# A change to a kernel

A Trainium2 kernel in raw Bass. Each change is traced through the code before it is run; then its result is given, and at the end why.

## The inputs

From the reference program:

~~~python
D_MODEL = 1024
BATCH = 1
SEQ = 512
DEPTH = 1
MLA_HEADS = 8
MLA_NOPE = 64
MLA_ROPE = 32
MLA_V = 64
MLA_QK = MLA_NOPE + MLA_ROPE
MLA_Q_RANK = 384
MLA_KV_RANK = 256
ROPE_THETA = 10000.0
NSA_HEADS = 8
NSA_KV_HEADS = 2
NSA_GROUP = NSA_HEADS // NSA_KV_HEADS
NSA_HEAD_DIM = 64
N_BRANCH = 3
CMP_BLOCK = 32
CMP_STRIDE = 16
CMP_HIDDEN = 128
SEL_BLOCK = 64
SEL_TOP_N = 16
WINDOW = 512
FORCE_SCORE = 1e4
REL_BUCKETS = 32
REL_MAX_DIST = 128
D_FF = 4 * D_MODEL
Q_BLOCK = 128
SEL_Q_BLOCK = 64
EPS = 1e-6
MLA_OUT = MLA_HEADS * MLA_V
NSA_OUT = NSA_HEADS * NSA_HEAD_DIM
MIX_WIDTH = MLA_OUT + NSA_OUT
IN_SPLIT_SIZES = (MLA_Q_RANK, MLA_KV_RANK, MLA_ROPE, NSA_HEADS * NSA_HEAD_DIM,
                  2 * N_BRANCH * NSA_KV_HEADS * NSA_HEAD_DIM, N_BRANCH * NSA_HEADS)
D_IN = sum(IN_SPLIT_SIZES)
kernel_name = "hymba_mla_nsa_hybrid_block"
_drawn_inputs = setup_inputs
def setup_inputs(seed: int = 0) -> dict:
    key = jax.random.key(seed)
    ks = jax.random.split(key, 21)
    L = DEPTH
    def nrm(k, shape, scale):
        return jax.random.normal(k, shape, jnp.float32) * scale
    def gain(k, shape):
        return 1.0 + 0.01 * jax.random.normal(k, shape, jnp.float32)
    return {
        "x": nrm(ks[0], (BATCH, SEQ, D_MODEL), 1.0),
        "ln1_g": gain(ks[1], (L, D_MODEL)),
        "w_in": nrm(ks[2], (L, D_MODEL, D_IN), D_MODEL ** -0.5),
        "mla_cq_norm_g": gain(ks[3], (L, MLA_Q_RANK)),
        "mla_ckv_norm_g": gain(ks[4], (L, MLA_KV_RANK)),
        "mla_w_uq": nrm(ks[5], (L, MLA_Q_RANK, MLA_HEADS * MLA_QK), MLA_Q_RANK ** -0.5),
        "mla_w_ukv": nrm(ks[6], (L, MLA_KV_RANK, MLA_HEADS * (MLA_NOPE + MLA_V)), MLA_KV_RANK ** -0.5),
        "mla_q_gain": gain(ks[7], (L, MLA_QK)),
        "mla_k_gain": gain(ks[8], (L, MLA_QK)),
        "nsa_q_gain": gain(ks[9], (L, NSA_HEAD_DIM)),
        "nsa_k_gain": gain(ks[10], (L, N_BRANCH, NSA_HEAD_DIM)),
        "nsa_cmp_pe": nrm(ks[11], (L, 2, CMP_BLOCK, NSA_HEAD_DIM), 0.1),
        "nsa_cmp_w1": nrm(ks[12], (L, 2, CMP_BLOCK * NSA_HEAD_DIM, CMP_HIDDEN), (CMP_BLOCK * NSA_HEAD_DIM) ** -0.5),
        "nsa_cmp_w2": nrm(ks[13], (L, 2, CMP_HIDDEN, NSA_HEAD_DIM), CMP_HIDDEN ** -0.5),
        "rel_bias": nrm(ks[14], (REL_BUCKETS, NSA_HEADS), 0.5),
        "grp_norm_mla": gain(ks[15], (L, MLA_OUT)),
        "grp_norm_nsa": gain(ks[16], (L, NSA_OUT)),
        "w_o": nrm(ks[17], (L, MIX_WIDTH, D_MODEL), MIX_WIDTH ** -0.5),
        "ln2_g": gain(ks[18], (L, D_MODEL)),
        "w_up": nrm(ks[19], (L, D_MODEL, D_FF), D_MODEL ** -0.5),
        "w_down": nrm(ks[20], (L, D_FF, D_MODEL), D_FF ** -0.5),
    }
def setup_inputs(seed=0):
    import zlib
    import numpy as np
    out = dict(_drawn_inputs(seed))
    spreads = {}
    factors = {'ln1_g': 4.749,
     'mla_cq_norm_g': 8.0,
     'mla_ckv_norm_g': 7.623,
     'mla_q_gain': 8.0,
     'mla_k_gain': 8.0,
     'nsa_q_gain': 8.0,
     'nsa_k_gain': 8.0,
     'grp_norm_mla': 8.0,
     'grp_norm_nsa': 8.0,
     'ln2_g': 7.643}
    for name, (base, spread) in spreads.items():
        noise = np.random.default_rng([zlib.crc32(name.encode()), seed]).standard_normal(out[name].shape)
        drawn = base * np.exp(spread * noise) if base else spread * noise
        out[name] = __import__('jax').numpy.asarray(drawn.astype(out[name].dtype))
    for name, factor in factors.items():
        out[name] = (out[name] * factor).astype(out[name].dtype)
    return out
~~~

## The kernel

This version passes the check below. Parts that the changes do not touch are left out, as marked.

~~~python
from contextlib import ExitStack
import concourse.bass as bass
import numpy as np
from concourse import mybir
F32 = mybir.dt.float32
F32R = mybir.dt.float32r
ALU = mybir.AluOpType
ACT = mybir.ActivationFunctionType
AX = mybir.AxisListType
P = 128
D_MODEL, SEQ, D_FF = 1024, 512, 4096
NT = SEQ // P
KD = D_MODEL // P
HEADS = 8
NOPE, ROPE, QK, VD = 64, 32, 96, 64
Q_RANK, KV_RANK = 384, 256
HD = 64
# ... lines 18 to 20 left out
BUCKETS, MAX_DIST = 32, 128
# ... lines 22 to 25 left out
IN_BLOCKS = {
# ... lines 27 to 32 left out
BLOCK_COLS = {b: sum(n for _, n in cols) for b, cols in IN_BLOCKS.items()}
# ... lines 34 to 49 left out
    for half in range(2):
# ... lines 51 to 56 left out
SPLIT_AT = {n: m for m, n in enumerate(n for n, p in enumerate(PIECES) if p[3])}
SPLITS = list(SPLIT_AT)
NEAR = 640
FAR = SEQ + SEQ - CMP_STRIDE
FAR_LEAST = CMP_STRIDE * (NC - 1) + CMP_BLOCK - 1
VEC = NEAR + FAR
# ... lines 63 to 66 left out
    def mark(self, key=0):
        self.count += self.step
        self.known[self.name, key] = self.count
        return self.sem, self.step
    def at(self, key=0):
        return self.sem, self.known.get((self.name, key), self.step)
# ... lines 73 to 78 left out
QK_ROWS = [(b, t) for b in ("uq", "ukv") for t in range(NT)]
# ... lines 80 to 105 left out
def last_user(piece):
# ... lines 107 to 112 left out
        return (*what, i)
    if what[0] == "down":
# ... lines 115 to 124 stand in the diff
        SPLIT_AT_UNIT.setdefault(N_MLA + 58, []).append(_n)
    elif _g in (("nq", NT - 1), ("nkv", NT - 1)):
        SPLIT_AT_UNIT.setdefault(1 + unit_of(ROWS.index(_g), PIECES[SPLITS[_m]][1]), []).append(_n)
    elif _g in _early:
        SPLIT_AFTER.setdefault(DENSE[DENSE.index(_g) - 1], []).append(_n)
# ... lines 130 to 134 left out
for _name, _n in (("ident", P), ("mask", SEQ), ("rope", NT * 64), ("g_q", QK), ("g_k", QK), ("g_nq", HD), ("g_nk", 3 * HD),
                  ("pe", 2 * CMP_BLOCK // 2), ("w2", 2 * HD), ("rel", HEADS)):
    if _name == "rel":
        CONST_LOADED = _at
    CONST_AT[_name] = (_at, _n)
    _at += _n
CONST_COLS = _at
def build(nc, a, out, known):
    with ExitStack() as ctx:
        base = (nc.sbuf_base + 63) // 64 * 64
        top = [base]
        def place(name, cols, dt=F32, at=None, parts=P):
            off = top[0] if at is None else at
            if at is None:
                top[0] += cols * 4
            assert off + cols * 4 <= nc.sbuf_usable_end, (name, off)
            return nc.alloc_sbuf_tensor_at(name, [parts, cols], dt, offset=off)[:, :]
# ... lines 152 to 159 left out
        act_hi = place("act_hi", KD * SEQ, F32R).rearrange("p (k s) -> p k s", k=KD)
        act_lo = place("act_lo", KD * SEQ, F32R).rearrange("p (k s) -> p k s", k=KD)
        r_mla = top[0]
# ... lines 163 to 182 left out
        square = place("square", 512)
# ... lines 184 to 186 left out
        consts = place("consts", CONST_COLS)
        kr = place("kr", NT * ROPE).rearrange("p (t n) -> p t n", t=NT)
        gates = place("gates", NT * 24).rearrange("p (t n) -> p t n", t=NT)
        stats = place("stats", 384)
# ... lines 191 to 197 stand in the diff
        onehot = place("onehot", VEC, at=r_mk + 2560, parts=33)
        bias_vec = place("bias_vec", VEC, at=r_mk + 2560 + VEC * 4, parts=8)
        c_hi = place("c_hi", 5 * SEQ, F32R, at=r_bias).rearrange("p (k s) -> p k s", k=5)
        c_lo = place("c_lo", 5 * SEQ, F32R, at=r_bias + 5 * SEQ * 4).rearrange("p (k s) -> p k s", k=5)
        ln_row = place("ln_row", 2 * D_MODEL, at=r_work).rearrange("p (b n) -> p b n", b=2)
        ln_sq = place("ln_sq", D_MODEL, at=r_work + 8192)
        ln2_row = place("ln2_row", 2 * D_MODEL, at=r_mk).rearrange("p (b n) -> p b n", b=2)
# ... lines 205 to 219 left out
        gain_ln2 = place("gain_ln2", D_MODEL, at=r_nk)
# ... lines 221 to 229 left out
        def const(name, parts=P):
            at, n = CONST_AT[name]
            return consts[0:parts, at:at + n]
# ... lines 233 to 235 left out
        def stat(n):
            stat_at[0] += n
            assert stat_at[0] <= 384
            return stats[:, stat_at[0] - n:stat_at[0]]
        ss_ln, rs_ln = stat(NT), stat(NT)
        ss_c, rs_c, ss_kr = stat(2 * NT), stat(2 * NT), stat(NT)
        ss_row, rs_row = stat(16), stat(16)
        neg_max = stat(8 * 2)
        den, rden = stat(8 * 4), stat(8 * 4)
# ... lines 245 to 250 stand in the diff
        x_in = [signal(f"x_in{t}", 16) for t in range(NT)]
        raw_in = [signal(f"raw_in{s}", 16) for s in range(RAW)]
        ident_in = signal("ident_in", 16)
        consts_in, gain1_in, gainc_in = signal("consts_in", 16), signal("gain1_in", 16), signal("gainc_in", 16)
        onehot_in, vec_out = signal("onehot_in", 16), signal("vec_out", 16)
# ... lines 256 to 259 left out
        dense_done, turned = signal("dense_done"), signal("turned")
        scores, half_scored, mixed = signal("scores"), signal("half_scored"), signal("mixed")
        pair_hi, pair_lo = signal("pair_hi"), signal("pair_lo")
        squares, copied, turn_hi = signal("squares"), signal("copied"), signal("turn_hi")
        probs, relu_done, a_hi_done = signal("probs"), signal("relu_done"), signal("a_hi_done")
        act_pt, exp_small = signal("act_pt"), signal("exp_small")
        summed, scaled, turn_lo = signal("summed"), signal("scaled"), signal("turn_lo")
        lows, dve_pt, o_used = signal("lows"), signal("dve_pt"), signal("o_used")
        mixed_last = signal("mixed_last")
        dve_step, x2_done, sq_done, a_lo_done = signal("dve_step"), signal("x2_done"), signal("sq_done"), signal("a_lo_done")
        y_done = signal("y_done")
        rsqrt_done, pool_step, roped = signal("rsqrt_done"), signal("pool_step"), signal("roped")
        o_summed, mix_done = signal("o_summed"), signal("mix_done")
        vec_dram = nc.dram_tensor("bias_by_distance", [HEADS, VEC], F32, kind="Internal").ap()
        def bank_of(kind, key):
            return known.get(("bank", kind, key), 0)
# ... lines 276 to 280 left out
        def used_by(n):
            what, i, _, _ = PIECES[n]
            last = {"uq": Q_RANK // P, "ukv": KV_RANK // P, "wo": 2}.get(what, 4)
            if what[0] == "up":
                return dense_done.at((*what, i))
            if what[0] == "down":
                return mixed.at((*what, NT - 1)) if i == UP_HALF // 2 - 1 else piece_used.at(n)
            if i % last < last - 1:
                return piece_used.at(n)
# ... lines 290 to 295 stand in the diff
            return tiles[:, :, ::-1]
        block = ctx.enter_context(nc.Block())
        @block.sync
# ... lines 299 to 312 stand in the diff
                    sp.dma_start(out[t * P:(t + 1) * P, c * 512:(c + 1) * 512],
                                 x[:, t, c * 512:(c + 1) * 512]).then_inc(*y_out.mark((t, c)))
            sp.wait_ge(*y_out.at((NT - 1, 1)))
        @block.gpsimd
        def _(pool):
            pool.memset(half_neg, -0.5).then_inc(*pool_step.mark("half"))
# ... lines 319 to 325 stand in the diff
                n = in_.shape[1]
                pool.tensor_tensor(out_, in_, half_neg[0:in_.shape[0], 0:n], ALU.pow).then_inc(*rsqrt_done.mark(key))
            pool.wait_ge(*pool_step.at("half"))
# ... lines 329 to 334 stand in the diff
            pool.wait_ge(*pool_step.at("gq"))
            for name, tab in (("g_q", tab_q), ("g_k", tab_k)):
                g = const(name)
                for n, lo, hi in ((0, 0, NOPE), (NOPE, NOPE, QK), (QK, NOPE + 16, QK), (QK + 16, NOPE, NOPE + 16)):
                    w = hi - lo
                    gain = g[:, lo:hi].unsqueeze(1).to_broadcast([P, NT, w])
                    if n == 0:
                        ins = pool.tensor_scalar(tab[:, :, 0:w], gain, 1.0, 1.0, ALU.mult, ALU.mult)
# ... lines 343 to 350 stand in the diff
                    rsqrt((b, t), rs_c[:, c * NT + t:c * NT + t + 1], ss_c[:, c * NT + t:c * NT + t + 1], width)
            def head_rsqrt(name, t):
# ... lines 353 to 355 left out
                if name == "ukv":
                    pool.tensor_scalar(ss, ss, ss_kr[:, t:t + 1], 1.0, ALU.add, ALU.mult).then_inc(*pool_step.mark(("kr", t)))
                    pool.wait_ge(*pool_step.at(("kr", t)))
                rsqrt((name, t), rs, ss, QK)
            def rotate(name, t):
# ... lines 361 to 365 left out
                if i:
                    pool.wait_ge(*roped.at(QK_ROWS[i - 1]))
                pool.wait_ge(*scaled.at((name, t)))
                for lo, src in ((0, NOPE + 16), (16, NOPE)):
                    sin = tab[:, t, QK + lo:QK + lo + 16].unsqueeze(1).to_broadcast([P, HEADS, 16])
                    ins = pool.tensor_tensor(tmp[:, :, lo:lo + 16], row[:, :, src:src + 16], sin, ALU.mult)
                ins.then_inc(*pool_step.mark(("rot", name, t)))
                pool.wait_ge(*pool_step.at(("rot", name, t)))
                pool.wait_ge(*dve_step.at(("gain", name, t)))
                pool.tensor_tensor(fin[:, :, NOPE:QK], fin[:, :, NOPE:QK], tmp, ALU.add).then_inc(*roped.mark((name, t)))
            head_rsqrt(*QK_ROWS[0])
            for i, key in enumerate(QK_ROWS):
# ... lines 378 to 383 stand in the diff
            for b in ("nq", "nkv"):
# ... lines 385 to 395 left out
            def mix_row_of(g, t):
                pool.wait_ge(*squares.at(("mix", g, t)))
# ... lines 398 to 406 left out
                pool.tensor_scalar(mix_row[:, i % 2, :], src, rs_mix[:, at:at + 1], 1.0, ALU.mult, ALU.mult).then_inc(*pool_step.mark(("scaled", g, t)))
# ... lines 408 to 428 left out
            def ln2_rsqrt(t):
                pool.wait_ge(*squares.at(("ln2", t)))
# ... lines 431 to 435 left out
            ln2_rsqrt(1)
# ... lines 437 to 443 stand in the diff
                act.wait_ge(*raw_in[n % RAW].at(n))
                if m >= RING:
                    act.wait_ge(*used_by(SPLITS[m - RING]))
                act.activation(w_hi[:, m % RING, 0:width], raw[:, n % RAW, 0:width], ACT.Copy).then_inc(*hi_done.mark(n))
            def after(group):
                for n in SPLIT_AFTER.get(group, ()):
                    split_hi(n)
            def to_hi(key, dst, cols, width):
                act.wait_ge(*turned.at(key))
                src = TD[bank_of("T", key)][:, 0:cols * width].rearrange("p (k s) -> p k s", k=cols)
                if key[0] == "mix":
                    src = backwards(src)
                act.activation(dst, src, ACT.Copy).then_inc(*turn_hi.mark(key))
            def ln1_square(t):
                act.wait_ge(*x_in[t].at())
                if t:
                    act.wait_ge(*squares.at(("ln1", t - 1)))
                act.activation(ln_sq, x[:, t, :], ACT.Square, accum_out=ss_ln[:, t:t + 1]).then_inc(*squares.mark(("ln1", t)))
            def ln1_his(t):
# ... lines 463 to 502 stand in the diff
                src = TD[bank_of("T", key)][0:QK, :].rearrange("p (h s) -> p h s", h=4)
                if name == "uq":
                    src = backwards(src)
                dst = m_q[0:QK, t, 4 * half:4 * half + 4, :] if name == "uq" else m_k[0:QK, 4 * half:4 * half + 4, t * P:(t + 1) * P]
                act.activation(dst, src, ACT.Copy).then_inc(*copied.mark(("turned", key)))
            for i, (name, t) in enumerate(QK_ROWS):
# ... lines 509 to 511 left out
                src = [D[bank_of("D", (name, t, c))][:, 0:4 * w].rearrange("p (h n) -> p h n", h=4) for c in range(2)]
                if (name, t) == ("ukv", 1):
                    act.wait_ge(*vec_out.at())
# ... lines 515 to 522 stand in the diff
                        act.wait_ge(*summed.at(QK_ROWS[i - 1]))
                    act.activation(sq[:, 4 * c:4 * c + 4, :], src[c][:, :, 0:n], ACT.Square).then_inc(*squares.mark((name, t, c)))
                for c in range(2):
                    if i >= 2:
                        act.wait_ge(*roped.at(QK_ROWS[i - 2]))
                    if name == "ukv":
                        act.activation(m_v[:, t, 4 * c * VD:(4 * c + 4) * VD].rearrange("p (h n) -> p h n", h=4),
# ... lines 530 to 535 stand in the diff
                kind, t, h = UNITS[n]
                nk = 2 * P if kind == "cmp" else (t + 1) * P
                act.wait_ge(*lows.at(n))
                if n >= 2:
                    act.wait_ge(*turned.at(("p", n - 2)))
                if kind == "cmp":
                    act.activation(p_buf[:, n % 2, 0:nk], s_buf[:, n % 2, 0:nk], ACT.Exp, scale=-1.0).then_inc(*probs.mark(n))
                else:
                    m, d = (h + 8 * out_of(n)) % 16, h + 8 * (out_of(n) % 4)
                    act.activation(p_buf[:, n % 2, 0:nk], s_buf[:, n % 2, 0:nk], ACT.Exp, scale=-1.0,
                                   bias=neg_max[:, m:m + 1], accum_out=den[:, d:d + 1]).then_inc(*probs.mark(n))
            def pt_out(n):
                kind, t, h = UNITS[n]
                nk = 2 * P if kind == "cmp" else (t + 1) * P
                act.wait_ge(*turned.at(("p", n)))
# ... lines 551 to 553 left out
            def row_in(key):
# ... lines 555 to 563 left out
                before = (b, t - 1) if t else ("nq", NT - 1) if b == "nkv" else None
# ... lines 565 to 702 left out
        def _(dve):
            def split_lo(n):
                m, width = SPLIT_AT[n], PIECES[n][2]
                dve.wait_ge(*hi_done.at(n))
                dve.tensor_tensor(w_lo[:, m % RING, 0:width], raw[:, n % RAW, 0:width],
                                  w_hi[:, m % RING, 0:width].bitcast(F32), ALU.subtract).then_inc(*lo_done.mark(n))
            def after(group):
                for n in SPLIT_AFTER.get(group, ()):
                    split_lo(n)
            def to_lo(key, dst, hi, cols):
                dve.wait_ge(*turn_hi.at(key))
                src = TD[bank_of("T", key)][:, 0:cols * P].rearrange("p (k s) -> p k s", k=cols)
# ... lines 715 to 746 stand in the diff
            def latent_row(name, t):
                lo, hi, c = (0, Q_RANK, t) if name == "cq" else (Q_RANK, Q_RANK + KV_RANK, NT + t)
                dve.wait_ge(*rsqrt_done.at((name, t)))
# ... lines 750 to 771 stand in the diff
                                  AX.X, ALU.add).then_inc(*summed.mark((name, t)))
                after((name, t, 1))
            def head_rows(name, t):
                n, tab = (QK, tab_q) if name == "uq" else (NOPE, tab_k)
# ... lines 776 to 778 left out
                dve.wait_ge(*rsqrt_done.at((name, t)))
                dve.wait_ge(*copied.at((name, t, 1)))
                if name == "ukv":
                    dve.wait_ge(*copied.at(("kr", t)))
                    dve.tensor_tensor(row[:, :, NOPE:], kr[:, t, :].unsqueeze(1).to_broadcast([P, HEADS, ROPE]),
                                      rs.unsqueeze(2).to_broadcast([P, HEADS, ROPE]), ALU.mult)
                dve.tensor_tensor(row[:, :, 0:n], row[:, :, 0:n], rs.unsqueeze(2).to_broadcast([P, HEADS, n]),
                                  ALU.mult).then_inc(*scaled.mark((name, t)))
                before = (name, t - 1) if t else ("uq", NT - 1) if name == "ukv" else None
                if before:
                    dve.wait_ge(*turned.at((*before, 1)))
                if t == 0:
                    dve.wait_ge(*pool_step.at("g_q" if name == "uq" else "g_k"))
                dve.wait_ge(*scaled.at((name, t)))
# ... lines 793 to 801 stand in the diff
                kind, t, h = UNITS[n]
                b, nk = n % 2, (t + 1) * P
                bank = S[n % 2]
# ... lines 805 to 830 left out
                dve.tensor_copy(pt_buf[:, n % 2, 0:nk], TD[bank_of("T", ("p", n))][:, 0:nk]).then_inc(*dve_pt.mark(n))
# ... lines 832 to 908 left out
            def pair_los(n):
                if n - 1 in PAIR_KEYS:
# ... lines 911 to 913 left out
                    for g in range(2):
                        ps = slice(64 * g, 64 * g + 64)
                        for half in range(2):
                            ins = dve.tensor_tensor(act_lo[64 * half:64 * half + 64, 4 + g:8:2, cols], n_k[ps, :, cols],
# ... lines 918 to 975 left out
                    dve.tensor_copy(gates, TD[bank_of("T", "gates")][:, 0:NT * 24].rearrange("p (t n) -> p t n", t=NT)).then_inc(*dve_step.mark("gates"))
# ... lines 977 to 982 left out
                    dve.tensor_copy(bias_c[:, :, g, :], TD[bank_of("T", ("bc", g))].rearrange("p (t n) -> p t n", t=NT)).then_inc(*dve_step.mark(("bc", g)))
# ... lines 984 to 1038 left out
                dve.tensor_tensor(xs, D[bank_of("D", ("wo", g, t, c))], xs, ALU.add).then_inc(*x2_done.mark((g, t, c)))
            last = len(UNITS)
            dve.wait_ge(*bias_in.at())
            for n in range(N_MLA, last + 9):
# ... lines 1043 to 1065 left out
                if done >= N_MLA and done < last and UNITS[done][0] == "cmp":
                    mix_lows(1, UNITS[done][1])
# ... lines 1068 to 1087 stand in the diff
                for f in range(UP_HALF):
                    dve.wait_ge(*relu_done.at((half, f)))
                    if f >= 2 or half:
                        dve.wait_ge(*a_lo_done.at((half, f - 2) if f >= 2 else (0, UP_HALF - 2 + f)))
                    dve.tensor_tensor(sq_b[:, f % 2, :], relu_b[:, f % 2, :], relu_b[:, f % 2, :], ALU.mult).then_inc(*sq_done.mark((half, f)))
# ... lines 1093 to 1106 left out
        def _(pe):
            bank_users = {"D": [], "T": []}
            def take(kind, key, freed_by):
                users = bank_users[kind]
                if len(users) >= 2:
                    sig, k = users[-2]
                    pe.wait_ge(*sig.at(k))
                known["bank", kind, key] = len(users) % 2
                users.append((sig_key := freed_by))
                return (D if kind == "D" else T)[(len(users) - 1) % 2]
            def three(dst, act_cols, n, w_cols, start, stop):
                a_h, a_l = act_cols
                w_h, w_l = w_cols
                pe.matmul(dst, a_h, w_h, start=start, stop=False)
                pe.matmul(dst, a_h, w_l, start=False, stop=False)
                return pe.matmul(dst, a_l, w_h, start=False, stop=stop)
            def piece(what, i):
                n = PIECE_AT[what, i]
                pe.wait_ge(*lo_done.at(n))
                m = SPLIT_AT[n] % RING
                return w_hi[:, m, :], w_lo[:, m, :]
            def used(ins, what, i):
                ins.then_inc(*piece_used.mark(PIECE_AT[what, i]))
            def turn(key, tiles, freed_by, kind="T", step=P):
                bank = take(kind, key, freed_by)
                if kind == "D":
                    known["bank", "T", key] = 2 + known["bank", "D", key]
                for i, tile in enumerate(tiles):
                    k, m = tile.shape
# ... lines 1136 to 1144 stand in the diff
                n = BLOCK_COLS[block_]
                key = (block_, t)
# ... lines 1147 to 1154 stand in the diff
                        k = 2 * i + j
                        ins = three(dst, (act_hi[:, k, t * P:(t + 1) * P], act_lo[:, k, t * P:(t + 1) * P]), n,
                                    (h[:, j * n:(j + 1) * n], l[:, j * n:(j + 1) * n]), k == 0, k == KD - 1)
                    if i < 3 and t == NT - 1:
                        used(ins, block_, i)
                if pieces[-1] == 3:
                    ins.then_inc(*dense_done.mark(key))
            def expand(name, t, c):
                k0, kn, w = (0, 3, 4 * QK) if name == "uq" else (3, 2, 4 * (NOPE + VD))
                key = (name, t, c)
                dst = take("D", key, (copied, key))[:, 0:w]
                pe.wait_ge(*turn_lo.at(("cq" if name == "uq" else "ckv", t)))
                for k in range(kn):
                    h, l = piece(name, k)
                    ins = three(dst, (c_hi[:, k0 + k, t * P:(t + 1) * P], c_lo[:, k0 + k, t * P:(t + 1) * P]), w,
                                (h[:, c * w:(c + 1) * w], l[:, c * w:(c + 1) * w]), k == 0, k == kn - 1)
                    if t == NT - 1 and c == 1 and k < kn - 1:
                        used(ins, name, k)
                ins.then_inc(*dense_done.mark(key))
            def turn_heads(name, t):
                pe.wait_ge(*roped.at((name, t)))
# ... lines 1176 to 1207 stand in the diff
                kind, t, h = UNITS[n]
                nk = (t + 1) * P
                bank = S[n % 2]
                if n >= 2:
                    pe.wait_ge(*(dve_step.at(("c0", UNITS[n - 2][1])) if UNITS[n - 2][0] == "cmp" else lows.at(n - 2)))
                if kind == "mla":
                    if h % 4 == 0:
                        pe.wait_ge(*copied.at(("turned", ("ukv", t, h // 4))))
# ... lines 1216 to 1420 left out
def shape_constants():
    p = np.arange(P)
    mask = np.where(SEQ - 1 - p[:, None] - np.arange(SEQ)[None, :] >= 0, 0.0, MASKED).astype(np.float32)
    half = ROPE // 2
# ... lines 1425 to 1429 left out
    onehot = np.zeros((BUCKETS + 1, VEC), np.float32)
    onehot[t5_bucket(dist), np.arange(VEC)] = -1.0
    onehot[:, dist < 0] = 0.0
    onehot[BUCKETS, dist < 0] = 1.0
    return np.eye(P, dtype=np.float32), mask, rope.reshape(P, -1), onehot
def kernel(**inputs):
# ... lines 1436 to 1438 left out
    rows = lambda *gs: np.ascontiguousarray(np.broadcast_to(np.concatenate([g.reshape(-1) for g in gs])[None, :], (P, sum(g.size for g in gs))))
# ... lines 1440 to 1446 left out
        elif what in ("uq", "ukv"):
# ... lines 1448 to 1460 left out
    ident, mask, rope, onehot = shape_constants()
    pe = v["nsa_cmp_pe"][0].reshape(2, CMP_BLOCK // 2, P).transpose(2, 0, 1).reshape(P, -1)
    w2 = v["nsa_cmp_w2"][0].transpose(1, 0, 2).reshape(P, -1)
    consts = np.concatenate([ident, mask, rope, rows(v["mla_q_gain"]), rows(v["mla_k_gain"]), rows(v["nsa_q_gain"]),
                             rows(v["nsa_k_gain"]), pe, w2], axis=1)
# ... lines 1466 to 1472 stand in the diff
    known = {}
    for _ in range(2):
        nc = bacc.Bacc("TRN2", target_bir_lowering=False, num_devices=1)
        ins = {k: nc.dram_tensor(k, x.shape, mybir.dt.from_np(x.dtype), kind="ExternalInput").ap() for k, x in arrays.items()}
# ... lines 1477 to 1480 left out
~~~

## The check

Each version is built for the chip and then run in the instruction-level simulator with its race detector on. The run must end, and the outputs must be finite and agree with the reference within bounds. A version can fail by a data race, a semaphore race, a deadlock, NaN or inf, wrong values, a read of memory that it has not written, or a refusal by the build. The simulator fills memory that was never written with NaN and refuses most reads of bytes that still belong to an earlier tile.

## Change 1, to the kernel above

~~~diff
--- before.py
+++ after.py
@@ -115,10 +115,13 @@
         return (*what, i)
     return (what, NT - 1)
 SPLIT_AFTER, SPLIT_AT_UNIT = {}, {}
-_early = (("cq", NT - 1), ("ckv", NT - 1), ("uq", NT - 1, 1), ("ukv", NT - 1, 1))
+_early = (("uq", NT - 1, 1), ("ukv", NT - 1, 1))
+_named = (("cq", NT - 1), ("ckv", NT - 1))
 for _m, _n in enumerate(SPLITS[RING:]):
     _g = last_user(SPLITS[_m])
     _what = PIECES[_n][0]
+    if _g in _named:
+        continue
     if _what == "wo":
         SPLIT_AT_UNIT.setdefault(N_MLA + WO_SPLIT[PIECES[_n][1]], []).append(_n)
     elif _g == ("wo", 0, NT - 1, 1):
@@ -191,7 +194,7 @@
         tab_q = place("tab_q", NT * 128, at=r_onsa).rearrange("p (t n) -> p t n", t=NT)
         tab_k = place("tab_k", NT * 128, at=r_onsa + 2048).rearrange("p (t n) -> p t n", t=NT)
         o_mla = place("o_mla", NT * 512, at=r_mla).rearrange("p (t n) -> p t n", t=NT)
-        gain_ln1 = place("gain_ln1", D_MODEL, at=r_mla)
+        gain_row = place("gain_row", D_MODEL, at=r_mla, parts=1)
         c_row = place("c_row", NT * (Q_RANK + KV_RANK), at=r_mla + 4096).rearrange("p (t n) -> p t n", t=NT)
         r_mk = r_mla + NT * HEADS * P * 4
         gain_c = place("gain_c", Q_RANK + KV_RANK, at=r_mk)
@@ -245,6 +248,7 @@
         half_neg = stat(8)
         ss_mix, rs_mix = stat(2 * NT), stat(2 * NT)
         pe_col, kc_ss, kc_rs = stat(2), stat(1), stat(1)
+        ones = stat(P)[0:1, :]
         banks = [psum(f"bank{i}") for i in range(8)]
         D, T, S, O = banks[0:2], banks[2:4], banks[4:6], banks[6:8]
         TD = T + D
@@ -290,6 +294,10 @@
             return dense_done.at(last_user(n))
         def up_bank(half, f):
             return ((S + O) if half == 0 else (D + T))[f % 4]
+        def cq_bank(t):
+            return (S + O)[t]
+        def ckv_bank(t):
+            return (D + O)[t]
         def down_banks(half, c):
             return (D + T) if (half + c) % 2 == 0 else (S + O)
         def backwards(tiles):
@@ -299,14 +307,17 @@
         def _(sp):
             def load_x(t):
                 sp.dma_start(x[:, t, :], a["x"][t * P:(t + 1) * P, :]).then_inc(*x_in[t].mark())
-            load_x(0)
-            load_x(1)
+            sp.dma_start(gain_row, a["gain_ln1"]).then_inc(*gain1_in.mark())
             for n, (what, i, width, split) in enumerate(PIECES):
-                if n in (1, 2):
-                    load_x(n + 1)
+                if n < NT:
+                    load_x(n)
                 if n >= RAW:
                     sp.wait_ge(*raw_free(n - RAW))
                 sp.dma_start(raw[:, n % RAW, 0:width], a["weights"][n, :, 0:width]).then_inc(*raw_in[n % RAW].mark(n))
+                if n == 3:
+                    sp.dma_start(gain_c, a["gain_c"]).then_inc(*gainc_in.mark())
+                if n == 4:
+                    sp.dma_start(consts[:, P:CONST_LOADED], a["consts"][:, P:]).then_inc(*consts_in.mark())
             for t in range(NT):
                 for c in range(2):
                     sp.wait_ge(*y_done.at((t, c)))
@@ -319,7 +330,6 @@
             pool.memset(consts[0:33, CONST_AT["rel"][0]:CONST_AT["rel"][0] + 8], MASKED).then_inc(*pool_step.mark("rel0"))
             pool.wait_ge(*pool_step.at("rel0"))
             pool.dma_start(const("rel", 32), a["rel_bias"]).then_inc(*onehot_in.mark("rel"))
-            pool.dma_start(onehot, a["onehot"]).then_inc(*onehot_in.mark("table"))
             def rsqrt(key, out_, in_, width, after=None):
                 pool.tensor_scalar(in_, in_, 1.0 / width, EPS, ALU.mult, ALU.add).then_inc(*pool_step.mark(("ms", key)))
                 pool.wait_ge(*pool_step.at(("ms", key)))
@@ -329,6 +339,7 @@
             for t in range(NT):
                 pool.wait_ge(*squares.at(("ln1", t)))
                 rsqrt(("ln1", t), rs_ln[:, t:t + 1], ss_ln[:, t:t + 1], D_MODEL)
+            pool.dma_start(onehot, a["onehot"]).then_inc(*onehot_in.mark("table"))
             pool.wait_ge(*consts_in.at())
             pool.tensor_scalar(const("g_q"), const("g_q"), -float(QK) ** -0.5, 1.0, ALU.mult, ALU.mult).then_inc(*pool_step.mark("gq"))
             pool.tensor_scalar(const("g_nq"), const("g_nq"), -float(HD) ** -0.5, 1.0, ALU.mult, ALU.mult).then_inc(*pool_step.mark("gnq"))
@@ -343,8 +354,6 @@
                     else:
                         ins = pool.tensor_tensor(tab[:, :, n:n + w], gain, rope[:, :, n - NOPE:n - NOPE + w], ALU.mult)
                 ins.then_inc(*pool_step.mark(name))
-            pool.wait_ge(*dve_step.at("vec3"))
-            pool.dma_start(vec_dram, bias_vec).then_inc(*vec_out.mark())
             for c, (b, width) in enumerate((("cq", Q_RANK), ("ckv", KV_RANK))):
                 for t in range(NT):
                     pool.wait_ge(*squares.at((b, t)))
@@ -378,6 +387,9 @@
                 if i + 1 < len(QK_ROWS):
                     head_rsqrt(*QK_ROWS[i + 1])
                 rotate(*key)
+                if i == 2:
+                    pool.wait_ge(*dve_step.at("vec3"))
+                    pool.dma_start(vec_dram, bias_vec).then_inc(*vec_out.mark())
             pool.wait_ge(*vec_out.at())
             pool.wait_ge(*dense_done.at(("ukv", NT - 1, 1)))
             pool.dma_start(bias, bass.AP(vec_dram.tensor, 0, [[1, P], [VEC, HEADS], [1, SEQ]])).then_inc(*bias_in.mark())
@@ -437,7 +449,6 @@
             ln2_rsqrt(0)
         @block.scalar
         def _(act):
-            act.dma_start(gain_ln1, a["gain_ln1"]).then_inc(*gain1_in.mark())
             act.dma_start(ident, a["consts"][:, 0:P]).then_inc(*ident_in.mark())
             def split_hi(n):
                 m, width = SPLIT_AT[n], PIECES[n][2]
@@ -463,40 +474,49 @@
                 for half in range(2):
                     to_hi(("ln1", t, half), act_hi[:, 4 * half:4 * half + 4, t * P:(t + 1) * P], 4, P)
             ln1_square(0)
-            ln1_square(1)
-            act.dma_start(consts[:, P:CONST_LOADED], a["consts"][:, P:]).then_inc(*consts_in.mark())
-            act.dma_start(gain_c, a["gain_c"]).then_inc(*gainc_in.mark())
             split_hi(SPLITS[0])
-            split_hi(SPLITS[1])
-            ln1_his(0)
-            ln1_square(2)
-            split_hi(SPLITS[2])
-            ln1_his(1)
-            split_hi(SPLITS[3])
-            ln1_square(3)
-            ln1_his(2)
-            ln1_his(3)
+            for t in range(1, NT):
+                ln1_square(t)
+                ln1_his(t - 1)
+                split_hi(SPLITS[t])
+            ln1_his(NT - 1)
             split_hi(SPLITS[4])
-            for t in range(NT):
+            def cq_out(t):
                 key = ("cq", t)
                 act.wait_ge(*dense_done.at(key))
-                bank = D[bank_of("D", key)]
                 if t:
                     act.wait_ge(*squares.at(("cq", t - 1)))
-                act.activation(square[:, 0:Q_RANK], bank[:, 0:Q_RANK], ACT.Square, accum_out=ss_c[:, t:t + 1]).then_inc(*squares.mark(key))
-                act.activation(c_row[:, t, 0:Q_RANK], bank[:, 0:Q_RANK], ACT.Copy).then_inc(*copied.mark(key))
-                after(key)
-            for t in range(NT):
+                act.activation(square[:, 0:Q_RANK], cq_bank(t)[:, 0:Q_RANK], ACT.Square, accum_out=ss_c[:, t:t + 1]).then_inc(*squares.mark(key))
+                act.activation(c_row[:, t, 0:Q_RANK], cq_bank(t)[:, 0:Q_RANK], ACT.Copy).then_inc(*copied.mark(key))
+            def ckv_out(t):
                 key = ("ckv", t)
+                bank = ckv_bank(t)
                 act.wait_ge(*dense_done.at(key))
-                bank = D[bank_of("D", key)]
                 act.wait_ge(*squares.at(("ckv", t - 1) if t else ("cq", NT - 1)))
                 act.activation(square[:, KV_RANK:KV_RANK + ROPE], bank[:, KV_RANK:KV_RANK + ROPE], ACT.Square, accum_out=ss_kr[:, t:t + 1]).then_inc(*squares.mark(("kr", t)))
                 act.activation(square[:, 0:KV_RANK], bank[:, 0:KV_RANK], ACT.Square, accum_out=ss_c[:, NT + t:NT + t + 1]).then_inc(*squares.mark(key))
                 act.activation(kr[:, t, :], bank[:, KV_RANK:KV_RANK + ROPE], ACT.Copy).then_inc(*copied.mark(("kr", t)))
                 act.activation(c_row[:, t, Q_RANK:], bank[:, 0:KV_RANK], ACT.Copy).then_inc(*copied.mark(key))
-                after(key)
-                to_hi(("cq", t), c_hi[:, 0:3, t * P:(t + 1) * P], 3, P)
+            def latent_hi(name, t):
+                lo, n = (0, 3) if name == "cq" else (3, 2)
+                to_hi((name, t), c_hi[:, lo:lo + n, t * P:(t + 1) * P], n, P)
+            cq_out(0)
+            cq_out(1)
+            cq_out(2)
+            for m in (5, 6, 7):
+                split_hi(SPLITS[m])
+            cq_out(3)
+            split_hi(SPLITS[8])
+            latent_hi("cq", 0)
+            latent_hi("cq", 1)
+            split_hi(SPLITS[9])
+            latent_hi("cq", 2)
+            latent_hi("cq", 3)
+            split_hi(SPLITS[10])
+            split_hi(SPLITS[11])
+            for t in range(NT):
+                ckv_out(t)
+            split_hi(SPLITS[12])
             def turned_out(name, t, half):
                 key = (name, t, half)
                 act.wait_ge(*turned.at(key))
@@ -515,8 +535,6 @@
                 if i >= 3:
                     for half in range(2):
                         turned_out(*QK_ROWS[i - 3], half)
-                if name == "uq":
-                    to_hi(("ckv", t), c_hi[:, 3:5, t * P:(t + 1) * P], 2, P)
                 for c in range(2):
                     act.wait_ge(*dense_done.at((name, t, c)))
                     if i:
@@ -530,6 +548,8 @@
                                        src[c][:, :, NOPE:], ACT.Copy).then_inc(*copied.mark(("v", t, c)))
                     act.activation(row[:, 4 * c:4 * c + 4, 0:n], src[c][:, :, 0:n], ACT.Copy).then_inc(*copied.mark((name, t, c)))
                     after((name, t, c))
+                if name == "uq":
+                    latent_hi("ckv", t)
             for half in range(2):
                 turned_out(*QK_ROWS[-3], half)
             def exp_unit(n):
@@ -715,32 +735,32 @@
                 if key[0] == "mix":
                     src = backwards(src)
                 dve.tensor_tensor(dst, src, hi.bitcast(F32), ALU.subtract).then_inc(*turn_lo.mark(key))
-            def ln_rows(t, name, gain):
-                dve.wait_ge(*rsqrt_done.at((name, t)))
-                rows_ = ln_row if name == "ln1" else ln2_row
-                before = t - 2 if name == "ln1" else t + 2
-                if before in range(NT):
-                    dve.wait_ge(*turned.at((name, before, 1)))
-                dve.scalar_tensor_tensor(rows_[:, t % 2, :], x[:, t, :], rs_ln[:, t:t + 1], gain, ALU.mult, ALU.mult).then_inc(*scaled.mark((name, t)))
+            def ln1_rows(t):
+                dve.wait_ge(*rsqrt_done.at(("ln1", t)))
+                for half in range(2):
+                    cols = slice(512 * half, 512 * half + 512)
+                    if t == 0:
+                        dve.wait_ge(*turned.at(("gain", half)))
+                    if t >= 2:
+                        dve.wait_ge(*turned.at(("ln1", t - 2, half)))
+                    dve.scalar_tensor_tensor(ln_row[:, t % 2, cols], x[:, t, cols], rs_ln[:, t:t + 1], D[half],
+                                             ALU.mult, ALU.mult).then_inc(*scaled.mark(("ln1", t, half)))
+            def ln2_rows(t):
+                dve.wait_ge(*rsqrt_done.at(("ln2", t)))
+                if t + 2 < NT:
+                    dve.wait_ge(*turned.at(("ln2", t + 2, 1)))
+                dve.scalar_tensor_tensor(ln2_row[:, t % 2, :], x[:, t, :], rs_ln[:, t:t + 1], gain_ln2, ALU.mult, ALU.mult).then_inc(*scaled.mark(("ln2", t)))
             def ln_lows(t, name):
                 for half in range(2):
                     to_lo((name, t, half), act_lo[:, 4 * half:4 * half + 4, t * P:(t + 1) * P],
                           act_hi[:, 4 * half:4 * half + 4, t * P:(t + 1) * P], 4)
-            dve.wait_ge(*gain1_in.at())
-            ln_rows(0, "ln1", gain_ln1)
-            split_lo(SPLITS[0])
-            ln_rows(1, "ln1", gain_ln1)
-            split_lo(SPLITS[1])
-            ln_lows(0, "ln1")
-            split_lo(SPLITS[2])
-            ln_rows(2, "ln1", gain_ln1)
-            ln_lows(1, "ln1")
-            split_lo(SPLITS[3])
-            ln_rows(3, "ln1", gain_ln1)
-            ln_lows(2, "ln1")
-            ln_lows(3, "ln1")
+            dve.memset(ones, 1.0).then_inc(*dve_step.mark("ones"))
+            for t in range(NT):
+                ln1_rows(t)
+                split_lo(SPLITS[t])
+                ln_lows(t, "ln1")
             split_lo(SPLITS[4])
-            for j in range(4):
+            def vec_out_of(j):
                 lo, hi = 512 * j, min(512 * (j + 1), VEC)
                 dve.wait_ge(*turned.at(("vec", j)))
                 dve.tensor_copy(bias_vec[:, lo:hi], TD[bank_of("T", ("vec", j))][0:8, 0:hi - lo]).then_inc(*dve_step.mark(f"vec{j}"))
@@ -750,22 +770,31 @@
                 dve.wait_ge(*copied.at((name, t)))
                 dve.scalar_tensor_tensor(c_row[:, t, lo:hi], c_row[:, t, lo:hi], rs_c[:, c:c + 1], gain_c[:, lo:hi],
                                          ALU.mult, ALU.mult).then_inc(*scaled.mark((name, t)))
+            def latent_lo(name, t):
+                lo, n = (0, 3) if name == "cq" else (3, 2)
+                at = (slice(None), slice(lo, lo + n), slice(t * P, (t + 1) * P))
+                to_lo((name, t), c_lo[at], c_hi[at], n)
             dve.wait_ge(*gainc_in.at())
+            latent_row("cq", 0)
+            latent_row("cq", 1)
+            for m in (5, 6):
+                split_lo(SPLITS[m])
+            latent_row("cq", 2)
+            split_lo(SPLITS[7])
+            latent_row("cq", 3)
+            split_lo(SPLITS[8])
+            latent_lo("cq", 0)
+            latent_lo("cq", 1)
+            split_lo(SPLITS[9])
+            latent_lo("cq", 2)
+            latent_lo("cq", 3)
+            split_lo(SPLITS[10])
+            split_lo(SPLITS[11])
             for t in range(NT):
-                after(("cq", t))
-                if t:
-                    latent_row("cq", t - 1)
-            latent_row("cq", NT - 1)
-            for t in range(NT):
-                after(("ckv", t))
-                to_lo(("cq", t), c_lo[:, 0:3, t * P:(t + 1) * P], c_hi[:, 0:3, t * P:(t + 1) * P], 3)
-                if t:
-                    latent_row("ckv", t - 1)
-            latent_row("ckv", NT - 1)
+                latent_row("ckv", t)
+            split_lo(SPLITS[12])
             def head_sums(name, t):
                 n = QK if name == "uq" else NOPE
-                if name == "uq":
-                    to_lo(("ckv", t), c_lo[:, 3:5, t * P:(t + 1) * P], c_hi[:, 3:5, t * P:(t + 1) * P], 2)
                 after((name, t, 0))
                 dve.wait_ge(*squares.at((name, t, 1)))
                 dve.tensor_reduce(ss_row[:, 8 * (t % 2):8 * (t % 2) + 8], qk_sq[:, 0:HEADS * n].rearrange("p (h n) -> p h n", h=HEADS),
@@ -793,9 +822,14 @@
                 dve.tensor_tensor(fin, row, tab[:, t, 0:QK].unsqueeze(1).to_broadcast([P, HEADS, QK]),
                                   ALU.mult).then_inc(*dve_step.mark(("gain", name, t)))
             head_sums(*QK_ROWS[0])
+            latent_lo("ckv", 0)
+            vec_out_of(0)
             for i, key in enumerate(QK_ROWS):
                 if i + 1 < len(QK_ROWS):
                     head_sums(*QK_ROWS[i + 1])
+                if i + 1 < NT:
+                    latent_lo("ckv", i + 1)
+                    vec_out_of(i + 1)
                 if i + 1 < len(QK_ROWS):
                     head_rows(*key)
             def low_unit(n):
@@ -1068,20 +1102,20 @@
                 for t in (3, 2):
                     if n - N_MLA == LN2_AT[t][1]:
                         dve.wait_ge(*gain2_in.at())
-                        ln_rows(t, "ln2", gain_ln2)
+                        ln2_rows(t)
                     if n - N_MLA == LN2_AT[t][2]:
                         ln_lows(t, "ln2")
             dve.wait_ge(*rsqrt_done.at(("mix", 1, 0)))
             dve.wait_ge(*turned.at(("mix", 1, 2)))
             dve.scalar_tensor_tensor(mix_row[:, 1, :], o_nsa[:, 0, :], rs_mix[:, NT:NT + 1], gain_grp[:, 512:1024],
                                      ALU.mult, ALU.mult).then_inc(*mixed_last.mark())
-            ln_rows(1, "ln2", gain_ln2)
+            ln2_rows(1)
             mix_lows(1, 0)
             ln_lows(1, "ln2")
             residual(1, 0, 0)
             after(("wo", 1, 0, 0))
             residual(1, 0, 1)
-            ln_rows(0, "ln2", gain_ln2)
+            ln2_rows(0)
             after(("wo", 1, 0, 1))
             ln_lows(0, "ln2")
             for half in range(2):
@@ -1136,9 +1170,12 @@
                     ins = pe.transpose(bank[0:m, i * step:i * step + k], tile, ident[0:k, 0:k])
                 ins.then_inc(*turned.mark(key))
             def turn_ln(name, t, kind="T"):
-                pe.wait_ge(*scaled.at((name, t)))
                 rows_ = ln_row if name == "ln1" else ln2_row
                 for half in range(2):
+                    if name == "ln1":
+                        pe.wait_ge(*scaled.at((name, t, half)))
+                    elif half == 0:
+                        pe.wait_ge(*scaled.at((name, t)))
                     turn((name, t, half), [rows_[:, t % 2, (4 * half + k) * P:(4 * half + k + 1) * P] for k in range(4)],
                          (turn_lo, (name, t, half)), kind=kind)
             def project(block_, t, pieces=range(4)):
@@ -1147,8 +1184,6 @@
                 if pieces[0] == 0:
                     take("D", key, (copied, key))
                 dst = D[known["bank", "D", key]][:, 0:n]
-                if block_ == "cq":
-                    pe.wait_ge(*turn_lo.at(("ln1", t, 1)))
                 for i in pieces:
                     h, l = piece(block_, i)
                     for j in range(2):
@@ -1176,32 +1211,66 @@
                 for half in range(2):
                     turn((name, t, half), [qk_out[:, (4 * half + h) * QK:(4 * half + h + 1) * QK] for h in range(4)],
                          (copied, ("turned", (name, t, half))))
-            pe.wait_ge(*ident_in.at())
-            turn_ln("ln1", 0)
-            turn_ln("ln1", 1)
-            project("cq", 0)
-            turn_ln("ln1", 2)
-            project("cq", 1)
-            turn_ln("ln1", 3)
-            pe.wait_ge(*onehot_in.at("table"))
-            for j in range(4):
-                lo, hi = 512 * j, min(512 * (j + 1), VEC)
-                bank = take("T", ("vec", j), (dve_step, f"vec{j}"))
-                pe.matmul(bank[0:8, 0:hi - lo], const("rel", 33), onehot[:, lo:hi], start=True, stop=True).then_inc(*turned.mark(("vec", j)))
-            project("cq", 2)
-            project("cq", 3)
+            def latent_part(name, i, t):
+                n = BLOCK_COLS[name]
+                dst = (cq_bank if name == "cq" else ckv_bank)(t)[:, 0:n]
+                pe.wait_ge(*turn_lo.at(("ln1", t, 1)))
+                if name == "ckv" and i == 0:
+                    if t < 2:
+                        take("D", ("ckv", t), (copied, ("ckv", t)))
+                    else:
+                        pe.wait_ge(*copied.at(("cq", t)))
+                h, l = piece(name, i)
+                for j in range(2):
+                    k = 2 * i + j
+                    ins = three(dst, (act_hi[:, k, t * P:(t + 1) * P], act_lo[:, k, t * P:(t + 1) * P]), n,
+                                (h[:, j * n:(j + 1) * n], l[:, j * n:(j + 1) * n]), k == 0, k == KD - 1)
+                if i == 3:
+                    ins.then_inc(*dense_done.mark((name, t)))
+                elif t == NT - 1:
+                    used(ins, name, i)
             def turn_latent(name, t):
                 lo, n = (0, 3) if name == "cq" else (Q_RANK, 2)
                 pe.wait_ge(*scaled.at((name, t)))
                 turn((name, t), [c_row[:, t, lo + k * P:lo + (k + 1) * P] for k in range(n)], (turn_lo, (name, t)))
-            for t in range(NT):
-                project("ckv", t)
-                turn_latent("cq", t)
+            def vec(j):
+                lo, hi = 512 * j, min(512 * (j + 1), VEC)
+                bank = take("T", ("vec", j), (dve_step, f"vec{j}"))
+                pe.matmul(bank[0:8, 0:hi - lo], const("rel", 33), onehot[:, lo:hi], start=True, stop=True).then_inc(*turned.mark(("vec", j)))
+            pe.wait_ge(*gain1_in.at())
+            pe.wait_ge(*dve_step.at("ones"))
+            for half in range(2):
+                bank = take("D", ("gain", half), (scaled, ("ln1", NT - 1, half)))
+                pe.matmul(bank, ones, gain_row[:, 512 * half:512 * half + 512], start=True, stop=True).then_inc(*turned.mark(("gain", half)))
+            pe.wait_ge(*ident_in.at())
+            turn_ln("ln1", 0)
+            latent_part("cq", 0, 0)
+            turn_ln("ln1", 1)
+            latent_part("cq", 1, 0)
+            latent_part("cq", 0, 1)
+            latent_part("cq", 1, 1)
+            turn_ln("ln1", 2)
+            latent_part("cq", 2, 0)
+            latent_part("cq", 2, 1)
+            for i in range(3):
+                latent_part("cq", i, 2)
+            turn_ln("ln1", 3)
+            for t in range(3):
+                latent_part("cq", 3, t)
+            for i in range(4):
+                latent_part("cq", i, 3)
+            for i in range(4):
+                for t in range(NT):
+                    latent_part("ckv", i, t)
+                turn_latent("cq", i)
             for i in range(len(QK_ROWS)):
+                for c in range(2):
+                    expand(*QK_ROWS[i], c)
                 if i < NT:
                     turn_latent("ckv", i)
-                for c in range(2):
-                    expand(*QK_ROWS[i], c)
+                    if i == 0:
+                        pe.wait_ge(*onehot_in.at("table"))
+                    vec(i)
                 if i >= 2:
                     turn_heads(*QK_ROWS[i - 2])
             def score_unit(n):
@@ -1466,7 +1535,7 @@
     assert consts.shape[1] == CONST_LOADED
     arrays = {
         "x": v["x"][0], "weights": weights, "consts": consts, "onehot": onehot, "rel_bias": v["rel_bias"],
-        "gain_ln1": rows(v["ln1_g"]), "gain_c": rows(v["mla_cq_norm_g"], v["mla_ckv_norm_g"]),
+        "gain_ln1": v["ln1_g"].reshape(1, -1), "gain_c": rows(v["mla_cq_norm_g"], v["mla_ckv_norm_g"]),
         "gain_grp": rows(v["grp_norm_mla"], v["grp_norm_nsa"]), "gain_ln2": rows(v["ln2_g"]),
     }
     arrays = {k: np.ascontiguousarray(x) for k, x in arrays.items()}
~~~

### Trace

1. The hunks, in order.
   - `_early` loses cq/ckv. `_named` groups get no scheduled split.
   - `gain_ln1` [128,1024] becomes `gain_row` [1,1024] at `r_mla`.
   - `ones = stat(P)[0:1, :]` is added in `stats`.
   - `cq_bank` = (S+O)[t] and `ckv_bank` = (D+O)[t].
   - SP: order of x, gain_row, weights, gain_c and consts.
   - Pool: the onehot load moves after the ln1 rsqrts, and the `vec_dram` store after `rotate` of row 2.
   - ACT: a hand-written order of splits 0..12, `cq_out`, `ckv_out`, `latent_hi`.
   - DVE: `ln1_rows` by halves with D[half] as gain; `latent_lo`, `vec_out_of`.
   - PE: gain matmuls, `latent_part`, `vec(i)`, and expand before the ckv turn.
   - Host: `gain_ln1` reshaped to (1, 1024).

2. Space in `stats`: ss_ln/rs_ln 8, ss_c/rs_c/ss_kr 20, rows 32, neg_max 16, den/rden 64, half_neg 8, mix 16, pe/kc 4, which is 168. Adding 128 gives 296 against 384. It fits.

3. Are the gain matmul's operands written and legal? `ones` is [1,128], written by `dve.memset(ones, 1.0)` with mark "ones", and PE waits on it. `gain_row` is loaded by SP and PE waits `gain1_in`. K=1, N=512 fp32 is one bank. The result broadcasts the gain over 128 partitions. DVE then reads x from SBUF and D[half] from PSUM, one PSUM tensor input, as the Trainium skill permits. At t=0 it waits `turned ("gain", half)`; later t follow on the same engine. Host shape (1,1024) matches.

4. Who overwrites `D[half]`? Takes on D: gain0 index 0, gain1 index 1, ckv0 index 2, ckv1 index 3. The ckv0 take waits `scaled ("ln1", 3, 0)`, and ckv1 waits half 1, the last reads of each gain. Parity gives D[0], D[1], which equals `ckv_bank(0)` and `ckv_bank(1)`. The expand takes (4, 5) wait `copied ("ckv", 0)` and 1, incremented by the last ACT read in `ckv_out`. Closed.

5. S and O: cq uses S0, S1, O0, O1. ckv 2 and 3 reuse O0, O1 after `pe.wait_ge(*copied.at(("cq", t)))`, same banks. Does `score_unit`, waiting only for n >= 2, hit S early? PE earlier waited `scaled ("cq", t)`, and `latent_row` waited `copied`, so ACT's reads are over. O0/O1 close the same way through `scaled ("ckv", t)`. Accumulations for different t stand open together, but in different banks, so one group's start flag cannot clear another's bits.

6. Are splits complete? The old code split 0..4 by name, so RING is 5. m = 0..7 (four cq, four ckv pieces) skip SPLITS[5..12]. ACT names 5,6,7 / 8 / 9 / 10,11 / 12, and DVE the same splits in the same order, with 7 apart from 5,6. Each once, in order.

7. Ring waits. Split 5 needs `piece_used` cq 0, given by `latent_part("cq", 0, 3)`; PE gets there after `turn_ln("ln1", 3)` and part 3 of t = 0..2, needing lo 3, done in DVE's t=3 trip. Splits 6, 7 likewise. Split 8 needs `dense_done ("cq", 3)`, already waited by `cq_out(3)`. Split 9 needs ckv piece 0 used at t=3: that needs `copied` cq 2 and 3, both before on ACT. Splits 10, 11 need ckv 1, 2 used; 12 needs `dense_done ("ckv", 3)`, after `ckv_out(3)`. In every `used` mark of `latent_part` t=3 is issued last of that piece's users: for cq, i=0 goes t=0,1,2,3 in program order.

8. Does the ckv/turn interleave lock? `turn_latent("cq", 2)` takes T behind `turn_lo ("cq", 0)`. DVE reaches `latent_lo("cq", 0)` after rows cq 2, 3 and splits 7, 8; ACT reaches `latent_hi("cq", 0)` after split 8. None waits on turn cq 2. ckv piece 1 needs lo 5, which DVE does after `latent_row("cq", 1)`. DVE's split 9 needs ACT's, which follows turned cq 0 and 1; PE turns cq 1 after ckv 1. No cycle.

9. The opening loop. ACT: square 1, his 0, split 1. DVE `ln1_rows(1)` follows `ln_lows(0)`, which needs his 0, which needs x1, issued by SP before weight 1. PE's `turn_ln 1` takes T behind `turn_lo` of t=0. Trip 3: his 2 follows square 3; x3 is issued before the wait for weight 3. `gain_c` and consts come after weights 3 and 4, whose raw slots are freed by lows issued earlier; the lines of `raw_free` are left out.

10. The head rows. T order: ckv0, vec0, ckv1, vec1, ckv2, vec2, heads uq0 (two), ckv3, vec3, heads uq1.
   - ckv1 waits `turn_lo ckv 0`: DVE does it after `head_sums(0)`, ACT after row 0. vec1 waits vec0.
   - i=2: uq0 half 0 waits `turn_lo ckv 2`, half 1 vec2. DVE does both in its trip 1 before `head_rows(1)`, which waits `turned (uq,0,1)`. Holds.
   - `latent_hi("ckv", 2)` comes after ACT's wait for `roped` row 0; `head_rows(0)` ran in DVE's trip 0. Holds.
   - i=3: ckv3 waits `copied ("turned", uq 0 half 0)`, which ACT does at the start of its trip 3.
   - Pool after `rotate` row 2 waits vec3; DVE does vec3 before `head_rows(2)`, so it is early enough. ACT waits `vec_out` at ("ukv", 1), i=5, later than Pool's i=2.
   The order closes.

11. Overlays. If `m_q` covers `r_mla` (its placing is left out), each t has 4096 bytes: t=0 over `gain_row`, t=1..3 over `c_row` (4096..14336). `turned_out("uq", 1)` needs `turned` from PE trip 3, issued after `turn_latent("ckv", 3)`, the last `c_row` read. For `m_k` over onehot and `bias_vec` (`r_mk`+2560 up to 15744): ACT's first ukv write is at i=7, after the `vec_out` wait; vec3's matmul precedes vec3's copy and the store. `c_hi`/`c_lo` stay until `dense_done ("ukv", 3, 1)`.

12. `onehot_in` collects rel and table: the table wait is for 32, all increments of both, so neither DMA's early steps can satisfy it. `square`: each ckv write waits for the prior squares mark. T and D take counts before `project("nq")` remain even, so parity is as before.

13. Weighing: no place was followed to a failure. The riskiest new access is ckv0 and ckv1 overwriting the gain in D[0], D[1], closed by `(scaled, ("ln1", NT - 1, half))`. Next is the shared T rotation with vec inside the head rows, closed by `vec_out_of(i + 1)` ahead of `head_rows`. The left-out lines leave a small doubt about slots of raw. The forecast is that the version passes.

Verdict before the run: it passes the check (chance of passing: 86 in 100).

### Result

The version passed the check. It also gave the right result on a Trainium2 chip.

## Why change 1 passed

A near version deadlocked:

~~~text
DeadlockException: Deadlock detected!
simulate(): machine quiescent with 26 timeline(s) still parked — deadlock:
  core 0 I-149: parked on SemWait { wait: SyncWait { sync_type: semaphore, id: 119, ant_name: Some("lo_done"), wait_mode: sem_ge_imm, wait_value: Some(14), wait_reg: None }, receive_overhead_ns: 0 }
  core 0 I-2042: parked on SemWait { wait: SyncWait { sync_type: semaphore, id: 123, ant_name: Some("turned"), wait_mode: sem_ge_imm, wait_value: Some(22), wait_reg: None }, receive_overhead_ns: 11 }
[cut]
~~~

From that version to this one:

~~~diff
--- before.py
+++ after.py
@@ -828,9 +828,9 @@
                 if i + 1 < len(QK_ROWS):
                     head_sums(*QK_ROWS[i + 1])
-                if i + 1 < len(QK_ROWS):
-                    head_rows(*key)
                 if i + 1 < NT:
                     latent_lo("ckv", i + 1)
                     vec_out_of(i + 1)
+                if i + 1 < len(QK_ROWS):
+                    head_rows(*key)
             def low_unit(n):
                 kind, t, h = UNITS[n]
~~~

The change feeds the two-bank T rotation with `vec(i)` between the latent turns and the head turns, so DVE must free each T slot it reads before it waits on a turn that needs that slot. In PE's trip 2 the takes are ckv 2, `vec(2)`, then the two halves of `turn_heads` for uq 0. `take` waits on `users[-2]`: half 0 waits for `turn_lo` of ckv 2, half 1 for DVE's copy of vec 2.

In DVE's trip 1, `head_rows` of uq 1 waits `dve.wait_ge(*turned.at((*before, 1)))`, which is uq 0 half 1. `latent_lo("ckv", i + 1)` and `vec_out_of(i + 1)` stand before it, so both slots are freed first.

The near version puts `head_rows(*key)` first. DVE then waits for half 1, while PE waits at half 0 for ckv 2's low, which sits later on DVE. The message confirms the wait: turned marks count gain 2, ln1 8, cq 4, ckv and vec 0 to 2 six, making 20; half 0 is 21 and half 1 is 22, the value I-2042 is parked on. The engine of I-149 is not named; its wait for `lo_done` 14 is likely downstream, a split that DVE never reaches.

The deciding rule, from the code, is that a bank's reader must not queue behind a wait on that bank's next user.

The trace in hindsight. Step 10 decided it: "DVE does both in its trip 1 before head_rows(1), which waits turned (uq,0,1)" is exactly the order whose reversal deadlocked. Step 13 ranked the D-bank gain first and this rotation second; the near run shows the second to be a real edge. 

The sums recount: 168 + 128 = 296, and 2560 + 2 × 6592 = 15744. Step 9 rested on the left-out `raw_free`, step 11 on the unprinted place of `m_q` and `m_k`, and step 6 inferred RING as 5. The pass and the right result on the chip settle those doubts for this program.

To carry over. When a change interleaves new users into a two-bank PSUM rotation, list the takes in PE order and check that the reading engine frees each slot before it waits on the turn that takes that slot next.
